# A change to a kernel

A Trainium2 kernel in Tile. Each change is traced through the code before it is run; then its result is given, and at the end why.

## The inputs

From the reference program:

~~~python
D_MODEL = 1024
BATCH = 1
SEQ = 1024
DEPTH = 1
DEC_BATCH = 8
DEC_SEQ = 8
PAST_LEN = 2048
PAGE_SIZE = 128
A_WIDTH = D_MODEL // 2
A_GROUPS = 4
A_GROUP_DIM = A_WIDTH // A_GROUPS
A_CHUNK = 128
B_HEADS = 8
B_KV_HEADS = 2
B_HEAD_DIM = 64
B_GROUP = B_HEADS // B_KV_HEADS
B_WIDTH = B_HEADS * B_HEAD_DIM
B_KV_WIDTH = B_KV_HEADS * B_HEAD_DIM
WINDOW = 128
C_HEADS = 4
C_HEAD_DIM = 128
C_WIDTH = C_HEADS * C_HEAD_DIM
C_CONV = 4
C_CHUNK = 64
N_BRANCH = 3
EPS = 1e-6
IN_SPLITS = (A_WIDTH, A_WIDTH, A_WIDTH,
             B_WIDTH, B_KV_WIDTH, B_KV_WIDTH, B_WIDTH,
             2 * C_WIDTH, C_WIDTH, C_HEADS, C_HEADS, C_WIDTH, C_WIDTH,
             N_BRANCH * D_MODEL)
IN_WIDTH = sum(IN_SPLITS)
IN_OFFSETS = tuple(int(s) for s in np.cumsum(IN_SPLITS)[:-1])
kernel_name = 'gated_parallel_gmlp_swa_mlstm_decoder_step'
~~~

The reference program's inputs, by name, type and shape:

~~~text
x_prompt: float32 [1, 1024, 1024]
x_sample: float32 [8, 8, 1024]
cache_swa_k: float32 [1, 8, 128, 2, 64]
cache_swa_v: float32 [1, 8, 128, 2, 64]
state_mlstm_conv: float32 [1, 8, 3, 1024]
state_mlstm_C: float32 [1, 8, 4, 128, 128]
state_mlstm_n: float32 [1, 8, 4, 128]
state_mlstm_m: float32 [1, 8, 4]
c_prompt: float32 [1, 1024]
c_sample: float32 [8, 1024]
ada_w: float32 [1, 1024, 3072]
ada_b: float32 [1, 3072]
norm_g: float32 [1, 1024]
w_in: float32 [1, 1024, 8456]
b_in: float32 [1, 8456]
gmlp_vnorm_g: float32 [1, 512]
gmlp_ws: float32 [1, 4, 128, 128]
gmlp_bs: float32 [1, 4, 128]
swa_qnorm_g: float32 [1, 64]
swa_knorm_g: float32 [1, 64]
swa_sinks: float32 [1, 8]
mlstm_conv_w: float32 [1, 4, 1024]
mlstm_conv_b: float32 [1, 1024]
mlstm_f_bias: float32 [1, 4]
mlstm_hnorm_g: float32 [1, 512]
w_branch_a: float32 [1, 512, 1024]
w_branch_b: float32 [1, 512, 1024]
w_branch_c: float32 [1, 512, 1024]
w_out: float32 [1, 1024, 1024]
~~~

## The kernel

This version passes the check below. Parts that the changes do not touch are left out, as marked.

~~~python
from contextlib import ExitStack
import concourse.bass as bass
import concourse.tile as tile
from concourse import mybir
from concourse.masks import make_identity
from concourse._compat import with_exitstack
F32 = mybir.dt.float32
F32R = mybir.dt.float32r
U8 = mybir.dt.uint8
AF = mybir.ActivationFunctionType
ALU = mybir.AluOpType
AX = mybir.AxisListType
NT = 1088
CH = ((0, 384), (384, 384), (768, 320))
TILES = tuple((128 * i, 128) for i in range(8)) + ((1024, 64),)
NEG = -1.0e30
EPS = 1e-6
XP = 1115
XC = 1112
FILL = (11000, 11000)
PLAN = ((6, "y", 0), (5, "v", 0), (2, "s", 0.3), (4, "p", 0.3), (0, "q", 0.4))
SL = 1170
HT = NT // 2
# ... lines 24 to 34 stand in the diff
    V, S, G, T = nc.vector, nc.scalar, nc.gpsimd, nc.tensor
    w_in = I["w_in"][0]
    b_in = I["b_in"]
    ada_w = I["ada_w"][0]
    ada_b = I["ada_b"]
    w_out = I["w_out"][0]
    x_p = I["x_prompt"][0]
    x_s = I["x_sample"].rearrange("b t d -> (b t) d")
    cp = ctx.enter_context(tc.tile_pool(name="const", bufs=1))
    hp = ctx.enter_context(tc.tile_pool(name="hact", bufs=1))
    sp = ctx.enter_context(tc.tile_pool(name="slots", bufs=1))
    ctx.enter_context(tc.tile_pool(name="shift", bufs=1)).tile([128, 16], F32, name="shift")
    dp = ctx.enter_context(tc.tile_pool(name="dscr", bufs=1, space=bass.MemoryType.DRAM))
    one = ctx.enter_context(ExitStack())
    wp = one.enter_context(tc.tile_pool(name="wts", bufs=1))
    gp = one.enter_context(tc.tile_pool(name="gtmp", bufs=1))
    va = cp.tile([128, 9, 4], F32, name="va")
    psg = ctx.enter_context(tc.tile_pool(name="psg", bufs=3, space=bass.MemoryType.PSUM))
    pss = ctx.enter_context(tc.tile_pool(name="pss", bufs=3, space=bass.MemoryType.PSUM))
    def pg():
        return psg.tile([128, 512], F32, tag="g", name="pg")
    psu = ctx.enter_context(tc.tile_pool(name="psu", bufs=2, space=bass.MemoryType.PSUM))
    def pu_():
        return psu.tile([128, 512], F32, tag="u", name="pu")
    def pk():
        return pss.tile([128, 512], F32, tag="s", name="pk")
    def slot(tag, shape, dt=F32, name=None):
        return sp.tile(shape, dt, tag=tag, name=name or tag)
    def ct(shape, name, dt=F32):
        return cp.tile(shape, dt, name=name)
    ident = ct([128, 128], "ident")
    make_identity(nc, ident)
    def mm(out, lhsT, rhs, start, stop):
        T.matmul(out, lhsT=lhsT, rhs=rhs, start=start, stop=stop)
    def tr(out, in_):
        k = in_.shape[0]
        T.transpose(out, in_, ident[:k, :k])
    def kv(ap):
        return ap.rearrange("(k p) c -> p k c", p=128)
    def full(w, c0, n):
        v = kv(w[:, c0:c0 + n])
        return [v[:, 0:4], v[:, 4:8]]
    def pair(c0, c1):
        return [kv(w_in[:, c0:c0 + 128]), kv(w_in[:, c1:c1 + 128])]
# ... lines 79 to 84 left out
    def load_slab(i):
        if i in slabs or i >= len(specs):
            return
        with tc.high_priority():
            load_pieces(i)
    def load_pieces(i, raws=(None,) * 4):
        hl = wp.tile([128, 2, 2112], F32R, tag="hl", bufs=2, name="hl")
        off = 0
        for q, src in enumerate([x[:, j:j + x.shape[1] // 2] for x in specs[i] for j in (0, x.shape[1] // 2)]):
            k, n = src.shape[1], src.shape[2]
            m = k * n
            raw = raws[q] if raws[q] is not None else wp.tile([128, 528], F32, tag="raw", bufs=3, name="raw")
            nc.sync.dma_start(raw[:, :m].rearrange("p (k c) -> p k c", k=k), src)
            S.copy(hl[:, 0, off:off + m], raw[:, :m])
            V.tensor_tensor(hl[:, 1, off:off + m], raw[:, :m], hl[:, 0, off:off + m].bitcast(F32), ALU.subtract)
            off += m
        slabs[i] = hl
# ... lines 102 to 108 left out
    def wview(hl, part, n, base=0):
        v = hl[:, part, base:base + 8 * n] if base + 8 * n <= 2112 else hl[:, part, base:base + 4 * n]
        return v.rearrange("p (k c) -> p k c", c=n)
    hh, hlo = [], []
    cols = ct([128, 100], "cols")
    cwcol = ct([128, 32], "cwcol")
    bh = ct([128, 100], "bh")
    CAU, CAG, CBG, CQK, CO, CG, CM, CADA, CNG, CCB, CHN, CVN = 0, 4, 8, 12, 20, 24, 28, 52, 76, 84, 92, 96
    modA = ct([128, 8, 9], "modA")
    modB = ct([128, 8, 9], "modB")
# ... lines 119 to 125 left out
    def rsqrt(y, x, count):
        p, n = x.shape[0], x.shape[1]
        G.tensor_scalar(x, x, 1.0 / count, EPS, ALU.mult, ALU.add)
        G.tensor_tensor(y, x, mhalf[:p].broadcast_to([p, n]), ALU.pow)
    V.memset(onecol, 1.0)
    def gemm_T_steps(whi, wlo, K, ah, al, evac, cis=(0, 1, 2)):
        for ci in cis:
            c0, n = CH[ci]
            ps = pg()
            for k in range(K):
                mm(ps[:, :n], whi[:, k], ah[k][:, c0:c0 + n], k == 0, False)
                mm(ps[:, :n], whi[:, k], al[k][:, c0:c0 + n], False, False)
                mm(ps[:, :n], wlo[:, k], ah[k][:, c0:c0 + n], False, k == K - 1)
                if k < K - 1:
                    yield n
            with tc.high_priority():
                evac(ci, c0, n, ps)
            yield n
    def gemm_T(*args):
        for _ in gemm_T_steps(*args):
            pass
    def gemm_tok_steps(whi, wlo, K, N, n, ah, al, evac):
        t0, tn = TILES[n]
        ps = pg()
        for k in range(K):
            if n == 8:
                mm(ps[:, :N], ah[k][:, 1024:1152], whi[:, k], k == 0, False)
                mm(ps[:, :N], ah[k][:, 1024:1152], wlo[:, k], False, k == K - 1)
            else:
                mm(ps[:tn, :N], ah[k][:, t0:t0 + tn], whi[:, k], k == 0, False)
                mm(ps[:tn, :N], ah[k][:, t0:t0 + tn], wlo[:, k], False, False)
                mm(ps[:tn, :N], al[k][:, t0:t0 + tn], whi[:, k], False, k == K - 1)
            if k < K - 1:
                yield N
        if n == 8:
            t = gt(N, "ts")
            with tc.high_priority():
                S.copy(t[:64], ps[64:128, :N])
                V.tensor_tensor(t[:64], t[:64], ps[:64, :N], ALU.add)
            ps = t
        evac(ps)
        yield N
    def gemm_tok(whi, wlo, K, N, n, ah, al):
        out = []
        for _ in gemm_tok_steps(whi, wlo, K, N, n, ah, al, out.append):
# ... lines 171 to 174 left out
    def split(dst_hi, dst_lo, c0, n, src):
        S.copy(dst_hi[:, c0:c0 + n], src)
        V.tensor_tensor(dst_lo[:, c0:c0 + n], src, dst_hi[:, c0:c0 + n].bitcast(F32), ALU.subtract)
    def conv_evac(xp, f):
        b = cols[:, CQK + f:CQK + f + 1]
        def ev(ci, c0, n, ps):
            m = min(n, 1024 - c0)
            S.activation(xp[:, 3 + c0:3 + c0 + m], ps[:, :m], AF.Identity, bias=b, scale=1.0)
            if m < n:
                S.activation(xp[:, 1027:XP].rearrange("p (b j) -> p b j", j=11)[:, :, 3:11],
                             ps[:, m:n].rearrange("p (b j) -> p b j", j=8), AF.Identity, bias=b, scale=1.0)
# ... lines 186 to 190 left out
    with tc.tile_pool(name="start", bufs=1, side="right", reuse_waits="tile") as st:
# ... lines 192 to 195 left out
        def ada_load(j):
            for q in range(4):
                if j < 2:
                    raw = slot(f"y{4 * j + q}", [128, 1024], name="adaraw")
                else:
                    raw = hp.tile([128, 1024], F32, tag=f"h{'hl'[q % 2]}{2 * j + q // 2}", name="adaraw")
                base = (1024, 0)[q // 2] + 256 * j
                nc.sync.dma_start(raw.rearrange("p (k c) -> p k c", k=4),
                                  kv(ada_w[:, base:base + 256])[:, 4 * (q % 2):4 * (q % 2) + 4])
                ada_raw[j, q] = raw
        Ra = st.tile([32, 128], F32, name="Ra")
        R1 = st.tile([68, 128], F32, name="R1")
        R2 = st.tile([32, 128], F32, name="R2")
        def rows(dst, r0, src):
            n = src.shape[-1] // 128
            nc.sync.dma_start(dst[r0:r0 + n], src.rearrange("o (r c) -> (o r) c", c=128))
        xt = []
        def x_load(n):
# ... lines 214 to 227 stand in the diff
                rows(Ra, 24, I["norm_g"])
            elif step == "s":
                rows(R1, CAU, b_in[:, 0:512])
                rows(R1, CAG, b_in[:, 1024:1536])
                rows(R1, CBG, b_in[:, 2304:3840])
                rows(R1, CO, b_in[:, 4360:8456])
                rows(R1, CCB - 32, I["mlstm_conv_b"])
                rows(R1, CHN - 32, I["mlstm_hnorm_g"])
                rows(R1, CVN - 32, I["gmlp_vnorm_g"])
            elif step == "p1":
                load_pieces(1)
            else:
                {"a": ada_load, "x": x_load, "w": slab0_load}[step[0]](int(step[1]))
# ... lines 241 to 243 left out
            nc.sync.dma_start(cst[i], I["state_mlstm_conv"].rearrange("o b j (f c) -> (o b j f) c", c=128)[96 * i:96 * i + 96])
        nrow = st.tile([32, 128], F32, name="nrow")
        nc.sync.dma_start(nrow, I["state_mlstm_n"].rearrange("o b h d -> (o b h) d"))
        th = st.tile([72, 128], F32, name="th")
        S.activation(th, c72, AF.Tanh, scale=0.5)
        V.tensor_scalar(c72, c72, 0.5, None, ALU.mult)
        V.scalar_tensor_tensor(th, th, 1.0, c72, ALU.add, ALU.mult)
        ps = pk()
        tr(ps[:, 0:72], th)
        pv = ps[:, 0:72].rearrange("p (c k) -> p k c", k=8)
        V.memset(sT, 0.0)
        V.tensor_copy(sT[:, :, 0:9], pv)
# ... lines 256 to 274 stand in the diff
        last = {}
        def mod_a(j):
            pm = pk()
            for q in range(4):
                o = slice(256 * (q // 2), 256 * (q // 2) + 256)
                for kk in range(4):
# ... lines 281 to 287 stand in the diff
            pc = pk()
            if j == 0:
                tr(pc[:, 128:160], Ra)
                V.tensor_copy(cols[:, CADA:CADA + 32], pc[:, 128:160])
                V.tensor_scalar(cols[:, CADA + 8:CADA + 16], cols[:, CADA + 8:CADA + 16], 1.0, None, ALU.add)
            for q in range(4):
# ... lines 294 to 323 stand in the diff
        def part(k, ci, i):
            c0, n = CH[ci]
            if (ci, i) not in acc:
                acc[ci, i] = (pg, pg, pg, pu_, pu_, pk)[2 * ci + i]()
            ps = acc[ci, i]
            whi, wlo = (wview(hl0, p, 128, 1024 * i) for p in range(2))
            mm(ps[:, :n], whi[:, k], hh[k][:, c0:c0 + n], k == 0, False)
            mm(ps[:, :n], whi[:, k], hlo[k][:, c0:c0 + n], False, False)
            mm(ps[:, :n], wlo[:, k], hh[k][:, c0:c0 + n], False, k == 7)
            if k == 7:
                conv_evac(xp0[i], 4 * i)(ci, c0, n, ps)
# ... lines 335 to 342 stand in the diff
                V.tensor_copy(cols[:, 0:CADA], ps[:, 0:CADA])
                V.tensor_copy(cols[:, CCB:100], ps[:, CADA:68])
            elif step[0] == "G":
# ... lines 346 to 353 stand in the diff
        tr(ps[:, 128:160], R2)
        tr(ps[:, 160:192], nrow)
        for i in range(2):
            tr(ps[:, 192 + 96 * i:288 + 96 * i], cst[i])
        V.tensor_scalar(cwcol, ps[:, 128:160], 0.5, None, ALU.mult)
        V.tensor_copy(ncol, ps[:, 160:192])
        V.tensor_copy(convst, ps[:, 192:384].rearrange("p (c f) -> p f c", f=8))
        V.tensor_scalar(bh, cols, 0.5, None, ALU.mult)
        V.tensor_scalar(cols[:, CHN:CHN + 4], cols[:, CHN:CHN + 4], 0.25, None, ALU.mult)
        V.tensor_scalar(cols[:, CVN:CVN + 4], cols[:, CVN:CVN + 4], 0.5, None, ALU.mult)
    dmg = dp.tile([8, 128, NT], F32, name="dmg")
    dWT = dp.tile([128, 4, 128], F32, name="dWT")
# ... lines 366 to 370 left out
    with tc.tile_pool(name="cph", bufs=1, side="right", reuse_waits="tile") as c1:
# ... lines 372 to 377 left out
        def conv_finish(xp, f, dst):
# ... lines 379 to 383 left out
            S.activation(acc, xp[:, 0:XC], AF.Identity, bias=cbh[:, CCB + f:CCB + f + 1], scale=cwcol[:, f:f + 1])
# ... lines 385 to 409 left out
        for s, hs in ((0, (2, 3)), (1, (0, 1))):
            hl = next_slab()
            N = 264 if s == 0 else 256
# ... lines 413 to 416 left out
            for n, (t0, tn) in enumerate(TILES):
                ps = gemm_tok(wview(hl, 0, N), wview(hl, 1, N), 8, N, n, hh, hlo)
# ... lines 419 to 424 left out
            if s == 0:
                W = 1096
                ii = slot("m1", [4, W], name="ii")
                ff = slot("m2", [4, W], name="ff")
                for q in range(2):
                    ps = pk()
                    for i in range(4):
                        tr(ps[0:36, 128 * i:128 * i + 128], zif[:, 4 * q + i, :])
                    V.tensor_copy(ii[:, 512 * q:512 * q + 512], ps[0:4])
                    V.tensor_copy(ff[:, 512 * q:512 * q + 512], ps[32:36])
                def smpl(t):
                    return t[:, 1024:W].rearrange("p (b j) -> p b j", j=9)
                ps = pk()
                tr(ps[0:36, 0:64], zif[:64, 8, :])
# ... lines 439 to 444 left out
                ee = slot("m3", [4, W], name="ee")
                V.scalar_tensor_tensor(ee, ff, -1.0, ff, ALU.mult, ALU.min)
                S.activation(ee, ee, AF.Exp)
                S.activation(ee, ee, AF.Ln, bias=onecol[0:4], scale=1.0)
                V.scalar_tensor_tensor(ff, ff, 0.0, ee, ALU.min, ALU.subtract)
                V.memset(smpl(ff)[:, :, 0:1], 0.0)
                d0 = slot("y1", [4, W], name="d0")
# ... lines 452 to 454 left out
                cum = slot("y2", [4, W], name="cum")
                V.tensor_tensor_scan(cum, d0, ff, 0.0, ALU.mult, ALU.add)
                uu = slot("y3", [4, W], name="uu")
                V.tensor_tensor(uu, ii, cum, ALU.subtract)
# ... lines 459 to 462 left out
                MM = slot("y4", [4, W], name="MM")
                V.tensor_tensor_scan(MM, d0, uu, 0.0, ALU.add, ALU.max)
                mt = slot("y5", [4, W], name="mt")
# ... lines 466 to 478 left out
                V.tensor_tensor(pr3(wi), mprev[:, 0:8].unsqueeze(2).broadcast_to([4, 8, 128]), pr3(MM), ALU.subtract)
                V.tensor_tensor(sm3(wi), mprev[:, 8:16].unsqueeze(2).broadcast_to([4, 8, 8]), smpl(MM)[:, :, 1:9], ALU.subtract)
# ... lines 481 to 486 left out
                V.tensor_tensor(pr3(wsl), pr3(uu), pr3(MM)[:, :, 127:128].broadcast_to([4, 8, 128]), ALU.subtract)
                V.tensor_tensor(sm3(wsl), smpl(uu)[:, :, 1:9], smpl(MM)[:, :, 8:9].broadcast_to([4, 8, 8]), ALU.subtract)
                S.activation(GG[32:36], wsl, AF.Exp)
                S.activation(GG[64:68, 0:1024], mt[:, 0:1024], AF.Exp, scale=-1.0)
                S.activation(sm3(GG[64:68]), smpl(mt)[:, :, 1:9], AF.Exp, scale=-1.0)
# ... lines 492 to 497 left out
                for q in range(3):
                    ps = pk()
                    w = 4 if q < 2 else 1
                    for i in range(w):
                        t0, tn = TILES[4 * q + i]
                        tr(ps[:tn, 128 * i:128 * i + 68], GG[:, t0:t0 + tn])
# ... lines 504 to 514 left out
        G.affine_select(bmask[:64], bmask[:64], [[-8, 8]], ALU.is_ge, 0.0, base=0, channel_multiplier=1)
        G.affine_select(bmask[:64], bmask[:64], [[8, 8]], ALU.is_ge, 0.0, base=7, channel_multiplier=-1)
        V.tensor_copy(bmask[64:128], bmask[:64])
        hn = [None] * 4
        def head(h):
# ... lines 520 to 536 left out
            for g in range(3):
# ... lines 538 to 540 left out
                for i in range(w):
                    t0 = 128 * (4 * g + i)
                    mm(ps[:tn, tn * i:tn * i + tn], k[:, t0:t0 + tn], q[:, t0:t0 + tn], True, True)
                a0, a1 = 512 * g, min(512 * g + 512, NT)
# ... lines 545 to 551 left out
            for g in range(3):
# ... lines 553 to 555 left out
                for i in range(w):
                    t0 = 128 * (4 * g + i)
# ... lines 558 to 563 left out
            for g in range(3):
                pn = pk()
                for i in range(3):
                    n = 3 * g + i
                    t0, tn = TILES[n]
# ... lines 569 to 643 left out
            for g in range(3):
# ... lines 645 to 649 left out
                a0, a1 = 512 * g, min(512 * g + 512, NT)
                S.activation(hn[h][:, a0:a1], ps[:, 0:a1 - a0], AF.Copy, scale=cols[:, CHN + h:CHN + h + 1])
        head(0)
        for h in range(1, 4):
            hl = next_slab()
# ... lines 655 to 663 left out
        ps = pk()
# ... lines 665 to 676 left out
        for h in range(4):
            hl = next_slab()
            w = slot(f"y{h % 2}", [128, NT], name="wog")
            def ev_o(ci, c0, n, ps):
                S.activation(w[:, c0:c0 + n], ps[:, :n], AF.Tanh, bias=bh[:, CO + h:CO + h + 1], scale=0.5)
            gemm_T(wview(hl, 0, 128), wview(hl, 1, 128), 8, hh, hlo, ev_o)
            def ev_g(ci, c0, n, ps):
                t, z = gt(n, "tg"), gt(n, "zg")
                S.activation(t, ps[:, :n], AF.Tanh, bias=bh[:, CG + h:CG + h + 1], scale=0.5)
                S.activation(z, ps[:, :n], AF.Identity, bias=cols[:, CG + h:CG + h + 1], scale=1.0)
                V.scalar_tensor_tensor(z, t, 1.0, z, ALU.add, ALU.mult)
                V.scalar_tensor_tensor(w[:, c0:c0 + n], w[:, c0:c0 + n], 1.0, z, ALU.add, ALU.mult)
            gemm_T(wview(hl, 0, 128, 1024), wview(hl, 1, 128, 1024), 8, hh, hlo, ev_g)
            lastc = V.tensor_tensor(hn[h], hn[h], w, ALU.mult).ins
# ... lines 691 to 698 left out
    def t_split(x, t0, t1):
        S.copy(t0, x)
        V.tensor_tensor(t1, x, t0.bitcast(F32), ALU.subtract)
        return t0, t1
# ... lines 703 to 705 left out
    def t_next(x, q, k, kk, b, prev, to, c):
        def v(t):
            return t[:, c].bitcast(F32)
        V.tensor_tensor(x, v(half(hh, kk, b)), v(TT[prev, k][0]), ALU.subtract)
        V.tensor_tensor(x, x, v(TT[prev, k][1]), ALU.subtract)
        V.tensor_tensor(x, x, v(half(hlo, kk, b)), ALU.add)
# ... lines 712 to 715 left out
    def first_weights():
        raw = wp.tile([128, 528], F32, tag="raw", bufs=3, name="raw")
        nc.sync.dma_start(raw[:, :512].rearrange("p (k c) -> p k c", k=4), kv(w_in[:, 0:128])[:, 0:4])
        t = slot("m0", [128, 1040], F32R, name="pw")[:, 16:1040].rearrange("p (a c) -> p a c", a=2)
        S.copy(t[:, 0], raw[:, :512])
        V.tensor_tensor(t[:, 1], raw[:, :512], t[:, 0].bitcast(F32), ALU.subtract)
        first.append(t)
    kept = []
    keep = ExitStack()
    k1 = keep.enter_context(tc.tile_pool(name="keep", bufs=1, side="right", reuse_waits="tile"))
    pe = ctx.enter_context(ExitStack())
    with tc.tile_pool(name="bph", bufs=1, side="right", reuse_waits="tile") as b1:
        def bt(shape, name, dt=F32, bufs=1, tag=None):
            return b1.tile(shape, dt, tag=tag or name, bufs=bufs, name=name)
# ... lines 730 to 748 left out
        G.affine_select(mcT, mf, [[1, 128]], ALU.is_ge, 0.0, base=0, channel_multiplier=-1)
        G.affine_select(mf, mf, [[1, 128]], ALU.is_ge, 0.0, base=-1, channel_multiplier=-1)
# ... lines 751 to 753 left out
        G.affine_select(mT, mT, [[0, 16], [-1, 8]], ALU.is_ge, NEG, base=-1, channel_multiplier=1)
        mN = bt([32, 4, 4, 8], "mN", tag="st2", bufs=2)
        V.memset(mN, 0.0)
        G.affine_select(mN, mN, [[-8, 4], [0, 4], [0, 8]], ALU.is_ge, NEG, base=0, channel_multiplier=1)
        G.affine_select(mN, mN, [[8, 4], [0, 4], [1, 8]], ALU.is_ge, NEG, base=0, channel_multiplier=-1)
        sel4 = bt([4, 4, 4, 8], "sel4", tag="st2", bufs=2)
        V.memset(sel4, 1.0)
        G.affine_select(sel4, sel4, [[0, 4], [1, 4], [0, 8]], ALU.is_ge, 0.0, base=0, channel_multiplier=-1)
        G.affine_select(sel4, sel4, [[0, 4], [-1, 4], [0, 8]], ALU.is_ge, 0.0, base=0, channel_multiplier=1)
# ... lines 763 to 768 left out
        def masks():
            ps = pk()
            tr(ps[:, 0:128], mT.rearrange("p a t -> p (a t)"))
            tr(ps[:, 128:160], mN.rearrange("p a h t -> p (a h t)"))
# ... lines 773 to 785 left out
        def spatial(step):
            ps = pk()
            if step == 0:
                for g in range(4):
                    tr(ps[:, 128 * g:128 * g + 128], wsr[:, g])
                S.copy(WTp, ps.rearrange("p (g t) -> p g t", g=4))
                G.affine_select(WTp, WTp, [[0, 4], [1, 128]], ALU.is_ge, 0.0, base=0, channel_multiplier=-1)
# ... lines 793 to 797 left out
            G.affine_select(WTq, WTq, [[0, 4], [-8, 8], [0, 8]], ALU.is_ge, 0.0, base=0, channel_multiplier=1)
            G.affine_select(WTq, WTq, [[0, 4], [8, 8], [0, 8]], ALU.is_ge, 0.0, base=7, channel_multiplier=-1)
            nc.sync.dma_start(dWs, WTq)
        for nm, src in (("swa_k_s", "cache_swa_k"), ("swa_v_s", "cache_swa_v")):
            nc.sync.dma_start(O[nm][0, :, 0:120].rearrange("b j g d -> b (j g d)"),
                              I[src][0, :, 8:128].rearrange("b j g d -> b (j g d)"))
# ... lines 804 to 806 left out
        KT = [[slot(f"y{2 * g + p}", [128, 1152], F32R, name="KT") for p in range(2)] for g in range(2)]
        for g in range(2):
            for p in range(2):
                V.memset(KT[g][p][:, 0:128].bitcast(F32), 0.0)
# ... lines 811 to 815 left out
        def kv_tile(hl, n):
            tn = TILES[n][1]
            ps = gemm_tok(wview(hl, 0, 256), wview(hl, 1, 256), 8, 256, n, hh, hlo)
# ... lines 819 to 821 left out
        def k_norm(n0):
# ... lines 823 to 826 left out
            V.tensor_reduce(kr, sq, AX.X, ALU.add)
            kr2 = bt([128, 6], "kr2", bufs=2)
            rsqrt(kr2, kr, 64)
# ... lines 830 to 835 left out
                for b in range(8):
                    nc.sync.dma_start(O["swa_k_s"][0, b, 120:128], kout[8 * b:8 * b + 8, 1])
            V.tensor_tensor(v, v, kqg.unsqueeze(1).broadcast_to([128, 6, 64]), ALU.mult)
        def k_transpose(n):
            tn = TILES[n][1]
            kst = bt([128, 2, 2, 64], "kst", tag="st2", bufs=2)
            S.copy(kst[:tn], kn[:tn, n].rearrange("p (g d) -> p g d", d=64).unsqueeze(2).broadcast_to([tn, 2, 2, 64]))
            ps = pk()
            for g in range(2):
                tr(ps[:, tn * g:tn * g + tn], kst[:tn, g].rearrange("p r d -> p (r d)"))
            if n == 8:
                V.tensor_copy(kTn, ps[:, 0:128].rearrange("p (g t) -> p g t", g=2))
# ... lines 848 to 855 stand in the diff
                qhl[g] = next_slab()
                qraw[g] = [slot(f"m{2 * g + i}", [128, 9, 128], name="qraw") for i in range(2)]
                for i in range(2):
                    V.memset(qraw[g][i][64:128, 8], 1.0)
            hl = qhl[g]
            def ev_q(ps):
                with tc.high_priority():
                    for i in range(2):
                        V.tensor_tensor(qraw[g][i][:tn, n], ps[:tn, 128 * i:128 * i + 128],
                                        bqb[g][:tn, 128 * i:128 * i + 128], ALU.add)
            yield from gemm_tok_steps(wview(hl, 0, 256), wview(hl, 1, 256), 8, 256, n, hh, hlo, ev_q)
        def q_stats(g, n0):
            rr = bt([128, 3, 4], "rr", bufs=2)
            for i in range(2):
# ... lines 870 to 872 left out
                V.tensor_reduce(rr[:, :, 2 * i:2 * i + 2], qs.rearrange("p n (h d) -> p n h d", d=64), AX.X, ALU.add)
            rf = rr.rearrange("p n h -> p (n h)")
            r3 = bt([128, 3, 4], "r3", bufs=3)
            rsqrt(r3.rearrange("p n h -> p (n h)"), rf, 64)
# ... lines 877 to 881 left out
        newq = [None]
        def q_transpose(g, n):
            tn = TILES[n][1]
            pq = pk()
            for i in range(2):
                tr(pq[:, tn * i:tn * i + tn], qraw[g][i][:tn, n])
            QT = bt([128, 2, 2, 128], "QT", F32R, bufs=3) if n < 8 else bt([128, 8, 4, 8], "QTs", F32R, bufs=2)
            for r in range(2):
                a, b = slice(64 * r, 64 * r + 64), slice(64 - 64 * r, 128 - 64 * r)
                if n < 8:
                    src = pq[a, 0:256].rearrange("p (i t) -> p i t", i=2)
                    hi, lo = QT[a, :, r], QT[b, :, r]
# ... lines 894 to 901 stand in the diff
            def __init__(self, g, n):
                self.g, self.n = g, n
            def q(self):
                g, n = self.g, self.n
                self.QT = q_transpose(g, n)
                if n in (0, 3, 5):
                    with tc.issue_after(newq[0]):
                        q_stats(g, (n + 1) // 3 * 3)
                self.rr = r3s[g, n // 3][:, n % 3]
                if n == 7:
                    QTs[g] = q_transpose(g, 8)
            def s(self):
                g, n, QT, rr = self.g, self.n, self.QT, self.rr
                Sm = bt([128, 4, 128], "Sm", bufs=3)
                for hp_ in range(2):
                    pS = pk()
                    for i in range(2):
                        h = 2 * hp_ + i
                        o = pS[:, 256 * i:256 * i + 256]
                        mm(o, QT[:, 128 * h:128 * h + 128], KT[g][0][:, 128 * n:128 * n + 256], True, False)
                        mm(o, QT[:, 128 * h:128 * h + 128], KT[g][1][:, 128 * n:128 * n + 256], False, True)
                    pv = pS.rearrange("p (i w s) -> p i w s", i=2, w=2)
                    S.copy(Sm[:, 2 * hp_:2 * hp_ + 2], pv[:, :, 1])
# ... lines 925 to 927 left out
                V.reduce_max(nm, Sm, AX.X)
# ... lines 929 to 931 left out
                for h in range(4):
                    newS[0] = S.activation(Sm[:, h], Sm[:, h], AF.Exp, bias=nm[:, h:h + 1], scale=rr[:, h:h + 1],
                                           accum_out=dn[:, h:h + 1]).ins
# ... lines 935 to 939 left out
                for h in range(4):
                    S.activation(Sm[:, h], Sm[:, h], AF.Copy, scale=es[:, h:h + 1])
                self.Sm = Sm
            def p(self):
                n = self.n
                pT = pu_()
                for h in range(4):
                    j = 2 * (h % 2) + h // 2
                    tr(pT[:, 128 * j:128 * j + 128], self.Sm[:, h])
# ... lines 949 to 955 left out
            def v(self):
# ... lines 957 to 963 left out
                S.activation(o, pO[:, 0:256], AF.Copy, scale=0.5)
# ... lines 965 to 968 left out
        class Sample:
            def __init__(self, g, bg):
                self.g, self.bg = g, bg
            def q(self):
# ... lines 973 to 981 left out
                pK = pk()
                for b in range(4):
                    tr(pK[:, 128 * b:128 * b + 128], kcd[:, b].rearrange("p r d -> p (r d)"))
                self.kT = bt([128, 4, 128], "kTs", tag="QT", bufs=3)
                V.tensor_copy(self.kT, pK.rearrange("p (b j) -> p b j", b=4))
            def s(self):
                g, bg = self.g, self.bg
                Q4 = QTs[g][:, 128 * bg:128 * bg + 128].bitcast(F32)
                pS = pk()
                for b in range(4):
                    mm(pS[32 * b:32 * b + 32, 0:128], Q4[:, 32 * b:32 * b + 32], self.kT[:, b], True, True)
                mm(pS[:, 128:192], Q4, kTn[:, g], True, True)
# ... lines 994 to 997 left out
                V.reduce_max(nm, Sx, AX.X)
                V.scalar_tensor_tensor(nm, nm, -1.0, sc[1][:, g:g + 1], ALU.mult, ALU.min)
                es = bt([128, 1], "ess", bufs=2)
                S.activation(es, sc[0][:, g:g + 1], AF.Exp, bias=nm, scale=1.0)
                dn = bt([128, 1], "dns", bufs=3)
                newS[0] = S.activation(Sx, Sx, AF.Exp, bias=nm, scale=1.0, accum_out=dn).ins
# ... lines 1004 to 1006 left out
            def p(self):
                pT = pu_()
                tr(pT[:, 0:128], self.Sx[:, 0:128])
                tr(pT[0:64, 128:256], self.Sx[:, 128:192])
# ... lines 1011 to 1023 left out
            def y(self):
                py = pu_()
                tr(py[0:64, 0:128], self.ot)
                o = gt(64, "ys").rearrange("p (f t) -> p f t", f=2)
                for r in range(2):
                    S.copy(o[64 * r:64 * r + 64].rearrange("p f (b t) -> p b f t", t=8),
                           py[0:64, 0:128].rearrange("p (b f r t) -> p b f r t", f=2, r=2, t=8)[:, :, :, r])
                c0 = 1024 + 32 * self.bg
                nc.scalar.dma_start(dy[1, 2 * self.g:2 * self.g + 2, :, c0:c0 + 32].rearrange("f p t -> p f t"), o)
        bhl = {}
        def bg_chunk(f, ci):
            if ci == 0:
                if f % 2 == 0:
                    bhl[0] = next_slab()
            hl, o = bhl[0], 128 * (f % 2)
            def ev_b(ci, c0, n, ps):
                t = gt(n, "tb")
                S.activation(t, ps[:, :n], AF.Tanh, bias=bh[:, CBG + f:CBG + f + 1], scale=0.5)
                z = gt(n, "zb")
                S.activation(z, ps[:, :n], AF.Identity, bias=cols[:, CBG + f:CBG + f + 1], scale=1.0)
                V.scalar_tensor_tensor(z, t, 1.0, z, ALU.add, ALU.mult)
                nc.gpsimd.dma_start(dsg[f, :, c0:c0 + n], z)
            yield from gemm_T_steps(wview(hl, 0, 256)[:, :, o:o + 128], wview(hl, 1, 256)[:, :, o:o + 128], 8,
                                    hh, hlo, ev_b, (ci,))
# ... lines 1048 to 1050 left out
        def av_tile(s, n):
            tn = TILES[n][1]
# ... lines 1053 to 1058 left out
            hl = avb[s]
            def ev_a(ps):
                with tc.high_priority():
# ... lines 1062 to 1085 left out
        A = {}
# ... lines 1087 to 1134 left out
        hl = next_slab()
# ... lines 1136 to 1148 left out
        pe.enter_context(tc.manual_schedule(engines={mybir.EngineType.PE}))
# ... lines 1150 to 1162 left out
        def filler(cols, until=None):
# ... lines 1164 to 1173 left out
        for i in range(len(steps) + 6):
            w = FILL[0] if i < 18 else FILL[1]
            for d, ph, share in PLAN:
                if 0 <= i - d < len(steps):
                    if ph == "q" and i < 16:
                        filler(0, ("q", i // 8, min(8, i % 8 // 3 * 3 + (5 if i % 8 == 5 else 2))))
                    if ph == "y" and i - d == len(steps) - 1:
                        filler(1 << 30)
                        hl = bhl[0]
# ... lines 1183 to 1191 left out
    e2 = ctx.enter_context(tc.tile_pool(name="e2", bufs=1, reuse_waits="tile"))
    w3 = ctx.enter_context(tc.tile_pool(name="w3", bufs=1, reuse_waits="tile"))
    w2 = ctx.enter_context(tc.tile_pool(name="w2", bufs=1, reuse_waits="tile"))
# ... lines 1195 to 1206 left out
        r = w2.tile([128, 512], F32, tag="raw", bufs=5, name="raw2")
# ... lines 1208 to 1233 left out
    items = []
    def seven(cols2, order, final):
        st = {}
# ... lines 1237 to 1272 left out
        def collect(q, j, ps):
            last = {}
# ... lines 1275 to 1327 left out
        st = {}
# ... lines 1329 to 1348 left out
    Q7 = (1, 6, 7, 5, 3, 2, 4)
    def gate_pair(br, p, Tt):
        def final(i, h, j, x):
            b = CM + 8 * br + p + 4 * i
            S.activation(x, x, AF.Tanh, bias=bh[:, b:b + 1], scale=0.5)
            Tt[p + 4 * i, h, j] = x
        c = 5384 + 1024 * br + 128 * p
        items.extend(seven((c, c + 512), Q7, final))
    yh, yl = [None] * 4, [None] * 4
    stage, y2 = [], []
    ctx.enter_context(tc.tile_pool(name="shift2", bufs=1, side="right")).tile([128, 8], F32, name="shift2")
    y2.append(ctx.enter_context(tc.tile_pool(name="y2", bufs=1, side="right", reuse_waits="tile")))
    def t_in_place(k):
        t = y2[0].tile([128, 2, HT], F32, tag="yh1", name="tx")
        x, y = t[:, 0], t[:, 1]
        V.tensor_tensor(x, h32(hh, k + 4, 1), h32(hh, k, 1), ALU.subtract)
        V.tensor_tensor(y, h32(hlo, k + 4, 1), h32(hlo, k, 1), ALU.subtract)
        V.tensor_tensor(x, x, y, ALU.add)
        TT[7, k] = t_split(x, half(hh, k, 1), half(hlo, k, 1))
    def t_late(k):
        x = y2[0].tile([128, 2, HT], F32, tag="yh1", name="tx")[:, 0]
        t_next(x, 4, k, k + 4, 0, 6, t_tile(T4S[k]), slice(0, HT))
# ... lines 1371 to 1373 left out
    def gmlp_pair(g):
        u, z, late = {}, {}, []
        def mixed(h, j, x):
            r = part_(h, j)
            V.scalar_tensor_tensor(x, x, cols[:, CAU + g:CAU + g + 1], sA[g][:, r], ALU.add, ALU.mult)
        def final(i, h, j, x):
            r = part_(h, j)
            b = cols[:, CAG + g:CAG + g + 1]
            if i == 0:
                u[h, j] = x
                if sA[g] is None:
                    late.append((h, j, x))
# ... lines 1386 to 1390 left out
            else:
# ... lines 1392 to 1394 left out
                S.activation(t, x, AF.Tanh, bias=bh[:, CAG + g:CAG + g + 1], scale=0.5)
                if (h, j) not in u:
                    S.activation(x, x, AF.Identity, bias=b, scale=1.0)
# ... lines 1398 to 1404 left out
            S.copy(yh[g][:, r], x)
            V.tensor_tensor(yl[g][:, r], x, yh[g][:, r].bitcast(F32), ALU.subtract)
        return final
    def y_load(n):
        br = ORDER_BR[n]
        if not stage:
            stage.append(slot("m5", [128, 2, HT], name="stage"))
        for f in range(4):
            y_tiles(f)
            for b in range(2):
                c = slice(HT * b, HT * b + HT)
                x = stage[0][:, b]
                nc.sync.dma_start(x, dy[0 if br == 2 else 1, f, :, c])
                S.copy(yh[f][:, c], x)
                V.tensor_tensor(yl[f][:, c], x, yh[f][:, c].bitcast(F32), ALU.subtract)
    mh, ml = [None] * 8, [None] * 8
    lastm = [None] * 3
    def m_tiles(f):
        mh[f] = hp.tile([128, 1152], F32R, tag=f"hh{f}", name="mh")
        ml[f] = hp.tile([128, NT], F32R, tag=f"hl{f}", name="ml")
    def m_split(f, c0, n, x):
        lastm[1] = S.copy(mh[f][:, c0:c0 + n], x).ins
        lastm[2] = V.tensor_tensor(ml[f][:, c0:c0 + n], x, mh[f][:, c0:c0 + n].bitcast(F32), ALU.subtract).ins
        if c0 + n == NT:
            S.copy(mh[f][:, NT:1152], ml[f][:, 1024:NT].bitcast(F32))
    def proj(n, f, Tt):
# ... lines 1431 to 1433 left out
        def run(t):
            if n == 2 and f % 4 == 3:
                m_tiles(f)
            for h in range(2):
                for j in range(2):
# ... lines 1439 to 1444 left out
                    if n:
                        prev = mp(CUT[j][1], "mprev")
                        lastm[0] = nc.sync.dma_start(prev, dmg[f, :, c]).ins
                    with tc.high_priority():
                        lastev[0] = V.scalar_tensor_tensor(x, x, 1.0, ps, ALU.add, ALU.mult).ins
# ... lines 1450 to 1455 left out
        items.append((prep, run))
    gst, lastev = {}, [None]
    def gate_rows(g):
        def prep():
            for q in range(4):
                if q % 2 == 0:
                    gst["t"] = gst.get("t", []) + [y2[0].tile([128, 2, 512], F32, tag=f"yh{2 + q // 2}", name="graw")]
                raw = gst["t"][-1][:, q % 2]
                with tc.issue_after(newest[0]):
                    nc.sync.dma_start(raw.rearrange("p (k c) -> p k c", k=2),
                                      kv(ada_w[:, 2048 + 256 * g:2304 + 256 * g])[:, 2 * q:2 * q + 2])
                gst[g, q] = raw
        def run(_):
            pm = gst[g] = bank()
            for q in range(4):
                for kk in range(2):
                    i = 2 * (q % 2) + kk
                    mm(pm[32 * i:32 * i + 32, 0:256], sT[:, 2 * q + kk], gst[g, q][:, 256 * kk:256 * kk + 256], q < 2, q >= 2)
            gst[g, "s"] = mp(256, "gsb")
            S.copy(gst[g, "s"], pm[:, 0:256])
            gst[g, "m"] = mp(256, "mrow")[:9]
            nc.sync.dma_start(gst[g, "m"], ada_b[:, 2048 + 256 * g:2304 + 256 * g].broadcast_to([9, 256]))
        def run2(_):
            pm, m = gst[g], gst[g, "m"]
            mm(pm[0:9, 256:512], sel, gst[g, "s"], True, True)
            V.tensor_tensor(m, m, pm[:9, 256:512], ALU.add)
# ... lines 1482 to 1484 left out
    def act(f, *a):
        return (None, lambda _: [f(*x) for x in a] if a else f())
    def last_gate(_):
        c0, n, ps = kept[0]
        tz = y2[0].tile([128, 2, HT], F32, tag="yh1", name="tz")
        t, z = tz[:, 0, :n], tz[:, 1, :n]
        with tc.issue_after(splits[0][0]), tc.issue_after(splits[0][1]):
            S.activation(t, ps[:, :n], AF.Tanh, bias=bh[:, CBG + 3:CBG + 4], scale=0.5)
            S.activation(z, ps[:, :n], AF.Identity, bias=cols[:, CBG + 3:CBG + 4], scale=1.0)
            V.scalar_tensor_tensor(z, t, 1.0, z, ALU.add, ALU.mult)
        nc.gpsimd.dma_start(dsg[3, :, c0:c0 + n], z)
    it = [plain((0, 1024), gmlp_pair(0))]
    it += [seven((128 * g, 1024 + 128 * g), (1, 2, 5, 6, 3, 7, 4) if g == 1 else Q7, gmlp_pair(g)) for g in range(1, 4)]
    gr = [x for g in range(4) for x in gate_rows(g)]
    items += [(None, last_gate)] + it[0][:2] + [behind(t_late, 0, 1)] + it[0][2:4] + [behind(t_late, 2, 2), act(t_in_place, *((k,) for k in range(4)))] + it[0][4:5] + [act(t_late, (3,))] + it[0][5:]
    rest = it[1][:2] + [None] + it[1][2:3] + [None] + it[1][3:4] + [None] + it[1][4:5] + [None] + it[2][:1] + [None]
    rest += it[1][5:6] + [None] + it[1][6:] + [None] + it[2][1:2] + [None] + it[2][2:] + it[3]
    items += [x or gr.pop(0) for x in rest]
    def gate_b(f, b):
        if not stage:
            stage.append(slot("m5", [128, 2, HT], name="stage"))
        x, y = stage[0][:, 0], stage[0][:, 1]
        c = slice(HT * b, HT * b + HT)
        nc.sync.dma_start(x, dy[1, f, :, c])
        nc.sync.dma_start(y, dsg[f, :, c])
        with tc.issue_after(lastev[0]):
            V.tensor_tensor(x, x, y, ALU.mult)
        nc.sync.dma_start(dy[1, f, :, c], x)
    for n in range(3):
        Tt = {}
# ... lines 1515 to 1521 stand in the diff
                    items.append(act(gate_b, (p, i)))
    ready = {}
    def prepare(i):
        if i < len(items) and i not in ready:
            with tc.high_priority():
                ready[i] = items[i][0]() if items[i][0] else None
    for i in range(LEAD):
        prepare(i)
    for i in range(len(items)):
        prepare(i + LEAD)
        items[i][1](ready.pop(i))
    lastp = list(lastm)
# ... lines 1534 to 1546 left out
    def wo_load(i):
        for j in range(4):
# ... lines 1549 to 1552 left out
            src = kv(w_out[:, 256 * i:256 * i + 256])
            r = w2.tile([128, 512], F32, tag="raw", bufs=5, name="raw2")
            for u in range(2):
                nc.sync.dma_start(r[:, 256 * u:256 * u + 256], src[:, KS8[2 * j + u]])
            wo[i, j] = w_split(r, t)
    wo_load(0)
    for i in range(4):
        if i < 3:
            with tc.issue_after(lastp[0]), tc.issue_after(lastp[1]), tc.issue_after(lastp[2]):
                wo_load(i + 1)
        c = slice(256 * i, 256 * i + 256)
        for n in tuple(range(9)) if i < 3 else (8,) + tuple(range(8)):
            t0, tn = TILES[n]
            xr = tt(0, "xr")[:, 0:256]
            nc.sync.dma_start(xr[:tn], (x_p[t0:t0 + 128, c] if n < 8 else x_s[:, c]))
            ps = bank()
            for z in range(8):
# ... lines 1570 to 1574 left out
                else:
                    mm(ps[:, :256], mh[k][:, t0:t0 + 128], whi, z == 0, False)
                    mm(ps[:, :256], mh[k][:, t0:t0 + 128], wlo, False, False)
                    mm(ps[:, :256], ml[k][:, t0:t0 + 128], whi, False, z == 7)
            ot = tt(1, "oo")
            if n == 8:
                t = mp(256, "ts")
                S.copy(t[:64], ps[64:128, :256])
# ... lines 1583 to 1586 left out
            nc.sync.dma_start(O["y_p"][0, t0:t0 + 128, c] if n < 8 else
# ... lines 1588 to 1596 left out
def kernel(**inputs):
# ... lines 1598 to 1603 left out
    arrays, ins, outs = {}, {}, {}
    for name in _INS:
        a = _np.ascontiguousarray(inputs[name])
        arrays[f"in_{name}_dram"] = a
        ins[name] = nc.dram_tensor(f"in_{name}_dram", a.shape, _mybir.dt.from_np(a.dtype), kind="ExternalInput").ap()
    for i, (name, shape) in enumerate(_OUTS):
        outs[name] = nc.dram_tensor(f"out_{i}_dram", shape, _mybir.dt.float32, kind="ExternalOutput").ap()
    with _tile.TileContext(nc, schedule_with_timeline_sim=True) as tc:
        trunk_kernel(tc, ins, outs)
    r = _run(nc, [arrays], core_ids=[0])
    return tuple(r.results[0][f"out_{i}_dram"] for i in range(len(_OUTS)))
~~~

## The check

Each version is built for the chip and then run in the instruction-level simulator with its race detector on. The run must end, and the outputs must be finite and agree with the reference within bounds. A version can fail by a data race, a semaphore race, a deadlock, NaN or inf, wrong values, a read of memory that it has not written, or a refusal by the build. The simulator fills memory that was never written with NaN and refuses most reads of bytes that still belong to an earlier tile. Tile gives a tile its slot at its first write; tiles of one tag take their slots in the order in which the code first writes them, while other ready work may be reordered; a deadlock over slots is found when the kernel is built.

## Change 1, to the kernel above

~~~diff
--- before.py
+++ after.py
@@ -24,11 +24,13 @@
 HC = HT // 2
 CUT = ((0, 288), (288, 256))
 LEAD = 5
-LOADS = "x0 r x1 x2 a0 w0 a1 w1 x3 x4 x5 a2 x6 x7 x8 a3 s"
-STEPS = """N0 A0 B0 H00 H10 G000 G100 A1 B1 H20 H30 G200 G300 G001 G101 G201 G301
-N1 H01 H11 G01 G11 H21 H31 A2 G21 B2 G31 H40 H50 H41 G40 H51 G50 G41 N2 G51
-H02 H12 G020 H22 G120 H32 G220 H42 G320 A3 H52 G420 B3 G520 H60 G021 H70 G121 G221 H61 G321 G421 H71 P G521 S
-G60 H62 G70 H72 G61 G71 G620 G720 G621 G721"""
+LOADS = "x0 r x1 x2 a0 x3 x4 x5 w0 x6 x7 x8 w1 a1 a2 a3 s"
+STEPS = """Q0 N0 Q1 N1 Q2 N2
+T20 T30 T40 A0 T50 T60 T70 Q3 B0 H00 H10 N3 Q4 N4 Q5 N5 W0
+H01 H11 T21 T31 G000 G100 T41 T51 G010 G110 T61 T71 Q6 N6 Q7 N7 W1 Q8 N8
+H02 H12 T22 G001 G101 T32 G011 G111 T42 T52 G020 T62 G120 T72 G021 G121
+A1 B1 H20 H30 H21 H31 G20 G30 H22 G21 H32 G31 A2 G22 B2 G32 H40 H50 H41 H51 G40 G50 H42 G41 H52 A3 G51
+B3 G42 H60 G52 H70 H61 H71 G60 H62 G70 H72 P G61 G71 S G62 G72 X"""
 @with_exitstack
 def trunk_kernel(ctx: ExitStack, tc: tile.TileContext, I, O):
     nc = tc.nc
@@ -214,14 +216,19 @@
             xx = slot(f"m{n}", [128, 1024], name="xt") if n < 8 else st.tile([64, 1024], F32, name="xts")
             nc.sync.dma_start(xx[:TILES[n][1]], x_p[128 * n:128 * n + 128] if n < 8 else x_s)
             xt.append(xx)
+        xT0 = wp.tile([128, 2, 2112], F32, tag="hl", bufs=2, name="xT")
         hl0 = wp.tile([128, 2, 2112], F32R, tag="hl", bufs=2, name="hl")
         cur[0] = 1
+        raw0 = {}
         def slab0_load(i):
             raw = hp.tile([128, 1024], F32, tag=f"h{'hl'[i]}3", name="raw0")
             nc.sync.dma_start(raw.rearrange("p (k c) -> p k c", k=8), specs[0][i])
-            o = slice(1024 * i, 1024 * i + 1024)
-            S.copy(hl0[:, 0, o], raw)
-            G.tensor_tensor(hl0[:, 1, o], raw, hl0[:, 0, o].bitcast(F32), ALU.subtract)
+            raw0[i] = raw
+        def slab0_split(i):
+            for j in range(2):
+                o, r = slice(1024 * i + 512 * j, 1024 * i + 512 * j + 512), raw0[i][:, 512 * j:512 * j + 512]
+                S.copy(hl0[:, 0, o], r)
+                V.tensor_tensor(hl0[:, 1, o], r, hl0[:, 0, o].bitcast(F32), ALU.subtract)
         for step in LOADS.split():
             if step == "r":
                 rows(Ra, 0, ada_b)
@@ -256,19 +263,14 @@
         ss = st.tile([128, 16], F32, name="ss")
         V.memset(ss, 1.0)
         rst = st.tile([128, 16], F32, name="rstd")
-        def norm1(n):
+        def squares(n):
             tn = TILES[n][1]
             junk = st.tile([128, 1024], F32, name="junk")
             S.activation(junk[:tn], xt[n][:tn], AF.Square, accum_out=ss[:tn, n:n + 1])
-            y = rst[:, n:n + 1]
-            rsqrt(y, ss[:, n:n + 1], 1024)
-            V.tensor_scalar(xt[n][:tn], xt[n][:tn], y[:tn], None, ALU.mult)
-        def norm(g):
-            with ExitStack() as after:
-                for x in ("hf", "hl") if g else ():
-                    after.enter_context(tc.issue_after(last[x].ins))
-                for n in range(3 * g, 3 * g + 3):
-                    norm1(n)
+            rsqrt(rst[:, n:n + 1], ss[:, n:n + 1], 1024)
+        def norm(n):
+            tn = TILES[n][1]
+            V.tensor_scalar(xt[n][:tn], xt[n][:tn], rst[:tn, n:n + 1], None, ALU.mult)
         V.tensor_tensor(sel, ident[:, 0:9], ident[:, 32:41], ALU.add)
         for i in (64, 96):
             V.tensor_tensor(sel, sel, ident[:, i:i + 9], ALU.add)
@@ -281,7 +283,7 @@
                     mm(pm[32 * kk:32 * kk + 32, o], sT[:, 4 * (q % 2) + kk], ada_raw[j, q][:, 256 * kk:256 * kk + 256],
                        q % 2 == 0, q % 2 == 1)
             msb = st.tile([128, 512], F32, tag="msb", bufs=2, name="msb")
-            last["s"] = S.copy(msb, pm)
+            S.copy(msb, pm)
             last["msb"] = msb
         def mod_b(j):
             msb = last["msb"]
@@ -294,30 +296,51 @@
                 mm(pc[:, 16 * q:16 * q + 9], msb[:, 128 * q:128 * q + 128], sel, True, True)
             for d in range(2):
                 k = 2 * j + d
-                last["m"] = V.tensor_scalar(modA[:, k], pc[:, 16 * d:16 * d + 9], cols[:, CADA + 8 + k:CADA + 9 + k],
+                V.tensor_scalar(modA[:, k], pc[:, 16 * d:16 * d + 9], cols[:, CADA + 8 + k:CADA + 9 + k],
                                 cols[:, CNG + k:CNG + k + 1], ALU.add, ALU.mult)
                 V.tensor_scalar(modB[:, k], pc[:, 32 + 16 * d:32 + 16 * d + 9], cols[:, CADA + k:CADA + k + 1],
                                 None, ALU.add)
+        kept_x, places = {}, []
+        def place(n):
+            if not places:
+                places.append([xT0.rearrange("p a c -> p (a c)"), 0])
+            if places[-1][1] + n > places[-1][0].shape[1]:
+                places.append([slot(f"m{len(places) - 1}", [128, 1152], name="xT"), 0])
+            p = places[-1]
+            p[1] += n
+            return p[0][:, p[1] - n:p[1]]
+        def x_transpose(k, ci):
+            px = pk()
+            for i in range(3):
+                t0, tn = TILES[3 * ci + i]
+                tr(px[:, 128 * i:128 * i + tn], xt[3 * ci + i][:tn, 128 * k:128 * k + 128])
+            return px
+        def x_keep(k, ci):
+            n = CH[ci][1]
+            px = x_transpose(k, ci)
+            kept_x[k, ci] = place(n)
+            if k % 3:
+                V.tensor_copy(kept_x[k, ci], px[:, :n])
+            else:
+                S.copy(kept_x[k, ci], px[:, :n])
         def hprep(k, ci):
             if ci == 0:
                 hh.append(hp.tile([128, 1152], F32R, tag=f"hh{k}", name=f"hh{k}"))
                 hlo.append(hp.tile([128, NT], F32R, tag=f"hl{k}", name=f"hl{k}"))
             c0, n = CH[ci]
             hf = st.tile([128, 384], F32, tag="hf", name="hf", bufs=4)[:, :n]
-            px = pk()
-            for i in range(3):
-                t0, tn = TILES[3 * ci + i]
-                tr(px[:, 128 * i:128 * i + tn], xt[3 * ci + i][:tn, 128 * k:128 * k + 128])
+            px = kept_x[k, ci] if (k, ci) in kept_x else x_transpose(k, ci)
             m = min(n, 1024 - c0)
-            last["hf"] = S.activation(hf[:, 0:m], px[:, 0:m], AF.Identity, bias=modB[:, k, 0:1], scale=modA[:, k, 0:1])
+            S.activation(hf[:, 0:m], px[:, 0:m], AF.Identity, bias=modB[:, k, 0:1], scale=modA[:, k, 0:1])
             if m < n:
                 hs = hf[:, m:n].rearrange("p (b t) -> p b t", b=8)
                 V.tensor_tensor(hs, px[:, m:n].rearrange("p (b t) -> p b t", b=8),
                                 modA[:, k, 1:9].unsqueeze(2).broadcast_to([128, 8, 8]), ALU.mult)
                 V.tensor_tensor(hs, hs, modB[:, k, 1:9].unsqueeze(2).broadcast_to([128, 8, 8]), ALU.add)
             V.tensor_copy(hh[k][:, c0:c0 + n], hf)
-            last["hl"] = V.tensor_tensor(hlo[k][:, c0:c0 + n], hf, hh[k][:, c0:c0 + n].bitcast(F32), ALU.subtract)
-            if m < n:
+            V.tensor_tensor(hlo[k][:, c0:c0 + n], hf, hh[k][:, c0:c0 + n].bitcast(F32), ALU.subtract)
+        def pads():
+            for k in range(8):
                 S.copy(hh[k][:, NT:1152], hlo[k][:, 1024:NT].bitcast(F32))
         xp0 = [slot(f"y{1 + i}", [128, XP], name="xpad") for i in range(2)]
         acc = {}
@@ -335,8 +358,7 @@
         def start_step(step):
             d = [int(x) for x in step[1:]]
             if step == "P":
-                with tc.issue_after(last["hl"].ins), tc.issue_after(last["hf"].ins):
-                    load_pieces(1, [None] * 3 + [st.tile([128, 528], F32, name="raw1")])
+                load_pieces(1, [None] * 3 + [st.tile([128, 528], F32, name="raw1")])
             elif step == "S":
                 ps = pk()
                 tr(ps[:, 0:68], R1)
@@ -346,8 +368,9 @@
                 for i in d[2:] or range(2):
                     part(d[0], d[1], i)
             else:
-                {"N": norm, "A": mod_a, "B": mod_b, "H": hprep}[step[0]](*d)
-        with tc.manual_schedule(engines={mybir.EngineType.PE}):
+                {"Q": squares, "N": norm, "W": slab0_split, "A": mod_a, "B": mod_b, "T": x_keep, "H": hprep, "X": pads}[step[0]](*d)
+        ET = mybir.EngineType
+        with tc.manual_schedule(engines={ET.PE, ET.Activation, ET.DVE, ET.Pool}):
             for step in STEPS.split():
                 start_step(step)
         ps = pk()
@@ -848,8 +871,9 @@
                 return
             for g in range(2):
                 o, i = slice(128 * n + 128, 128 * n + 256), slice(128 * g, 128 * g + 128)
-                S.copy(KT[g][0][:, o], ps[:, i])
-                V.tensor_tensor(KT[g][1][:, o], ps[:, i], KT[g][0][:, o].bitcast(F32), ALU.subtract)
+                with tc.high_priority():
+                    S.copy(KT[g][0][:, o], ps[:, i])
+                    V.tensor_tensor(KT[g][1][:, o], ps[:, i], KT[g][0][:, o].bitcast(F32), ALU.subtract)
         def q_tile(g, n):
             tn = TILES[n][1]
             if n == 0:
@@ -894,8 +918,9 @@
                 else:
                     src = pq[a, 0:128].rearrange("p (i b t) -> p b i t", i=2, b=8)
                     hi, lo = QT[a, :, r::2], QT[b, :, r::2]
-                S.copy(hi, src)
-                newq[0] = V.tensor_tensor(lo, src, hi.bitcast(F32), ALU.subtract).ins
+                with tc.high_priority():
+                    S.copy(hi, src)
+                    newq[0] = V.tensor_tensor(lo, src, hi.bitcast(F32), ALU.subtract).ins
             return QT.rearrange("p i r t -> p (i r t)")
         newS = [None]
         class Prompt:
@@ -1515,7 +1540,7 @@
         for p in range(4):
             gate_pair(ORDER_BR[n], p, Tt)
             if p == 0 and n:
-                items.append((None, lambda _, n=n: y_load(n)))
+                items.insert(len(items) - 4, (None, lambda _, n=n: y_load(n)))
             for i in range(2):
                 proj(n, p + 4 * i, Tt)
                 if n == 0:
~~~

### Trace

1. Hunks in order.
 - `LOADS` and `STEPS` are rewritten: DMA order, and the order of squares, norms, transposes, mods, h preparation, partial GEMMs, P and S.
 - `x_load` area: a new `xT0` in `wp` tag `hl` (bufs=2) before `hl0`; `slab0_load` now only loads, and `slab0_split` splits in halves on ACT and DVE instead of Pool.
 - `norm1`/`norm(g)` become `squares(n)` and `norm(n)`; the `issue_after` edges go.
 - `mod_a`/`mod_b` drop `last["s"]` and `last["m"]`.
 - New `place`, `x_transpose`, `x_keep`: `xT0` plus slots m0, m1, ... of [128,1152]. `hprep` reads kept pieces; `pads` writes `hh[k][:, NT:1152]`.
 - P loses its `issue_after`; the dispatcher gains Q, W, T, X; manual order covers PE, Activation, DVE, Pool.
 - `high_priority` around the KT and QT splits.
 - `y_load` is inserted at `len(items) - 4`.

2. Does `place` overrun? `xT0` gives 2*2112 = 4224 columns. T20..T70 take 6*384 = 2304; T21, T31, T41, T51 bring 3840; T61 brings 4224, which is not `> 4224`. T71 opens m0 (`len(places) - 1` = 0) at 384; T22 and T32 bring 1024; T42 would reach 1344, so m1: T42, T52, T62 = 960; T72 would reach 1280, so m2. All are in bounds. The slots keep the size of `qraw`'s 9*128 = 1152 columns on the m tags, so that width adds nothing.

3. Are m0..m2 free by then? They hold xt[0..2], which among the transposes are read by those of ci=0 only: H00, H10 and T20..T70. T70 and H10 both come before T71. The norms write them in N0..N2, first in the list. Closed.

4. The `hl` rotation: first writes are `xT0` at T20, `hl0` at W0, slab 1 at P. With two slots, slab 1 needs `xT0` released. Its pieces are (2..7, 0) and (2..6, 1); the last readers are H70 and H61, both ahead of P in `H60 G52 H70 H61 H71 G60 H62 G70 H72 P`. ACT and DVE follow this same order, so no cycle arises there.

5. Raw slab tiles: `raw0[0]` is on hh3 and `raw0[1]` on hl3. W0 and W1 read them; hh[3] and hlo[3] are first written at H30, later. Ada tiles for j=2 are on h4/h5 and are read in A2 before H40; j=3 are on h6/h7 and are read in A3 before H60. For j<2 they are on y0..y7; `xp0` on y1, y2 is first written in an evacuation, after A0 and A1. Closed.

6. Are norms and mods ready for each H? Groups 0..2, 3..5, 6..8 are normed before H00, H01 and H02. `modA[:, k]` comes from B(k//2): B0 before H00, B1 before H20, B2 before H40, B3 before H60. `msb` is taken from the A just before each B (A0 B0, A1 B1, A2 B2, A3 B3). `cols[:, CADA:CADA + 32]` is columns 52..83 and is written in `mod_b(0)`. Closed.

7. GEMM parts: W0 writes `hl0` columns 0..1023 for i=0 before G000; W1 writes the half for i=1 before G001. For (ci=0, i=0) the order is 000, 100, 20, 30, 40, 50, 60, 70. For (1,1): 011, 111, 21, 31, 41, 51, 61, 71. For (2,1): 021, 121, 22, 32, 42, 52, 62, 72. Each follows its H step, start is k=0, stop is k=7. The Trainium skill says a group's first matmul must clear the bits of its bank; each accumulator has its own bank here (three `pg`, two `pu_`, one `pk`). Two `pk` banks remain from G021 on; `mod_a`, `mod_b` and `x_transpose` each evacuate before the next but one is needed. Closed.

8. Does the evacuation at k=7 have its operands? `part` ends with `if k == 7: conv_evac(xp0[i], 4 * i)(ci, c0, n, ps)`, called on the spot. It issues `S.activation(xp[:, 3 + c0:3 + c0 + m], ps[:, :m], AF.Identity, bias=b, scale=1.0)` with `b = cols[:, CQK + f:CQK + f + 1]`. CQK = 12, so f=0 reads column 12 and f=4 column 16.

9. Who writes columns 12 and 16? Step S: `tr(ps[:, 0:68], R1)`, then `V.tensor_copy(cols[:, 0:CADA], ps[:, 0:CADA])`, i.e. columns 0..51, and `cols[:, CCB:100]`. `mod_b(0)` writes only 52..83. The old list had `P G521 S` and then `G60 H62 G70`, so S came before every k=7 step.

10. The new tail is `G60 H62 G70 H72 P G61 G71 S G62 G72 X`. G70 has d = [7, 0], so both i run `conv_evac` on columns 0..383; G71 does the same on columns 384..767. Both stand ahead of S. Could the scheduler move S's copy ahead? Dependencies follow trace order: a read traced before the write gets a write-after-read edge, so S's copy waits for these ACTIVATEs. The manual order holds ACT and DVE to the list as well. Could the step be deferred? `start_step` runs in a plain loop over `STEPS.split()`, so no.

11. What is in column 12 then? `cols` is a tile of the bufs=1 const pool; its slot is given at `mod_b(0)`, so the read has an address, but bytes of columns 12 and 16 have no printed writer before S. Lines 119 to 125 are left out; a fill of `cols` there is not shown. The simulator has NaN there. The Trainium skill gives ACTIVATE as func(scale * in + bias) with a single fused affine, so Identity with a NaN bias gives NaN in `xp0[i][:, 3:771]`. `conv_finish` reads `xp[:, 0:XC]` with `AF.Identity`, so the NaN passes into the convolution for features 0 and 4, and on to head 0. A zero fill would instead drop the bias from those columns.

12. Remaining places. `pads` reads `hlo[k][:, 1024:NT]` after all H*2, so X is sound. `rsqrt` on Pool uses SBUF operands only. `slab0_split` reads SBUF F32 on DVE and is legal. The KT and QT priority changes leave operands as they were. `gate_pair` extends by seven items, so the `y_load` insertion lands after the third of them; the previous branch's `proj` items stand earlier in the list, and this branch's `proj` items follow. Nothing there fails on the printed lines.

13. Weighing: slots, banks and mod order close. The bias read in G70 and G71 before S is met on every schedule, because list order fixes it. The bytes lie in an already placed tile, and in this kernel no earlier tile owns them; the fault should surface as NaN out of the ACTIVATE rather than as a refused access. A report as an unwritten read is the nearest alternative. The forecast is a failure by NaN.

Verdict before the run: it produces NaN or inf (chance of passing: 5 in 100).

### Result

The version read memory that it had not written, or went out of bounds.

~~~text
RuntimeError: Attempt to read data for sbuf tensor cols_91 (id: 8) accessed memory that's uninitialized
~~~

## Trying a fix

Steps 9 to 11 found this fault: `cols_91` is the tile `cols`, whose columns 12 and 16 are the bias of the evacuations in G70 and G71, ahead of S. The message refuses that unwritten read. S must precede G70, the first k=7 step.

~~~diff
--- before.py
+++ after.py
@@ -31,5 +31,5 @@
 H02 H12 T22 G001 G101 T32 G011 G111 T42 T52 G020 T62 G120 T72 G021 G121
 A1 B1 H20 H30 H21 H31 G20 G30 H22 G21 H32 G31 A2 G22 B2 G32 H40 H50 H41 H51 G40 G50 H42 G41 H52 A3 G51
-B3 G42 H60 G52 H70 H61 H71 G60 H62 G70 H72 P G61 G71 S G62 G72 X"""
+B3 G42 H60 G52 H70 H61 H71 G60 H62 S G70 H72 P G61 G71 G62 G72 X"""
 @with_exitstack
 def trunk_kernel(ctx: ExitStack, tc: tile.TileContext, I, O):
~~~

S now fills columns 0 to 51 and 84 to 99 before any k=7 evacuation, on every ordered engine. Its `pk()` bank is one of the two that remain beside the one held by `acc[2, 1]`, and both copies of S release it at once. `R1` is loaded by the last step of `LOADS`, which waits on nothing that follows S. The remaining risk is a second fault in the rewritten order or in the left-out lines. Chance of passing: 85 in 100.

The patched version passed the check.

The run confirms the cause and that no second fault stands behind it in the simulator; the patched version was not run on a chip. The patch cures the fault: the bias columns are written before their first read. It gives up only the late place of S, since TensorE and VectorE now reach S's transpose and copies before G70. Just before G60, where the kernel had it, would do as well. No run tested the other hunks alone.

## Why change 1 failed

A read must be traced after the write that supplies its bytes; Tile then makes the reader wait, while the reverse order makes the copy wait for the reads and leaves them nothing. The rule comes from the code and the message. Before the change, S stood ahead of every k=7 step. A chip would be harmed too: the code adds whatever the bytes held as bias over columns 0 to 767 of both projections.

The trace in hindsight. The cause was right, but the manner forecast was not: NaN was expected, and the simulator refused the read. Steps 8 to 10 decided it. Step 13 is false in "should surface as NaN out of the ACTIVATE rather than as a refused access": the message reports an access to uninitialized memory. Step 11 carries the same mistake in "gives NaN in `xp0[i][:, 3:771]`": the run stopped at a read of `cols`. The result settles step 11's doubt over the omitted lines: no fill covers the bytes read. Step 12's count of seven items per `gate_pair` rested on left-out lines. The patched version keeps that insertion and passes.

To carry over. When a step list is reordered, trace everything that each step reads, the bias columns of an evacuation included, to a write that is traced earlier, in the list or before it.
